# Kernel start-up reworked so that input transposes run beside the first projection, with deeper weight prefetch, packed attention score tiles and one reciprocal store

A Trainium2 kernel in Tile, reviewed for correctness before it was run.

## The reference

~~~python
import math
import jax, jax.numpy as jnp
from jax import lax
import numpy as np
D_MODEL = 1024
BATCH = 1
SEQ = 512
DEPTH = 2
N_MIXERS = 2
N_CONV_LAYERS = (DEPTH + 1) // 2
N_ATTN_LAYERS = DEPTH // 2
D_FF = 2816
CONV_WIDTH = 3
HEAD_DIM = 64
N_HEADS = D_MODEL // HEAD_DIM
DILATION_GROUPS = ((128, 1), (512, 4), (2048, 16))
N_GROUPS = len(DILATION_GROUPS)
BLOCK = 128
N_BUCKETS = 32
MAX_EXACT = N_BUCKETS // 2
MAX_DISTANCE = 2048
RMS_EPS = 1e-6
NEG_INF = -1e30
kernel_name = "hybrid_shortconv_dilated_swa_macaron"
def rmsnorm(x, g):
    xf = x.astype(jnp.float32)
    y = xf * lax.rsqrt(jnp.mean(xf * xf, axis=-1, keepdims=True) + RMS_EPS) * g.astype(jnp.float32)
    return y.astype(x.dtype)
def swiglu(h, w_in, w_out):
    gate, up = jnp.split(h @ w_in, 2, axis=-1)
    return (jax.nn.silu(gate) * up) @ w_out
def short_conv_mixer(h, w_in, w_conv, w_out):
    b_gate, c_gate, u = jnp.split(h @ w_in, 3, axis=-1)
    v = c_gate * u
    T = v.shape[1]
    vp = jnp.pad(v, ((0, 0), (CONV_WIDTH - 1, 0), (0, 0)))
    conv = sum(w_conv[lag] * vp[:, CONV_WIDTH - 1 - lag:CONV_WIDTH - 1 - lag + T]
               for lag in range(CONV_WIDTH))
    return (b_gate * conv) @ w_out
def t5_bucket(dist):
    is_small = dist < MAX_EXACT
    nf = jnp.maximum(dist, 1).astype(jnp.float32)
    large = MAX_EXACT + (jnp.log(nf / MAX_EXACT) / math.log(MAX_DISTANCE / MAX_EXACT)
                         * (N_BUCKETS - MAX_EXACT)).astype(jnp.int32)
    large = jnp.minimum(large, N_BUCKETS - 1)
    return jnp.where(is_small, dist, large)
def band_bias(rel_bias_g, dilation, n_steps):
    i = jnp.arange(BLOCK)[:, None]
    j = jnp.arange(2 * BLOCK)[None, :]
    step = BLOCK + i - j
    in_band = (step >= 0) & (step <= n_steps)
    bucket = t5_bucket(jnp.clip(step, 0, n_steps) * dilation)
    bias = rel_bias_g[bucket]
    return jnp.transpose(bias, (2, 0, 1)).astype(jnp.float32), in_band
def dilated_group(q, k, v, bias, in_band, dilation):
    B, T, H, Dh = q.shape
    span = dilation * BLOCK
    Tp = -(-T // span) * span
    L = Tp // dilation
    Lb = L // BLOCK
    def to_sub(a):
        a = jnp.pad(a, ((0, 0), (0, Tp - T), (0, 0), (0, 0))).reshape(B, L, dilation, H, Dh)
        return jnp.transpose(a, (0, 2, 1, 3, 4)).reshape(B, dilation, Lb, BLOCK, H, Dh)
    def with_prev(a):
        prev = jnp.pad(a, ((0, 0), (0, 0), (1, 0), (0, 0), (0, 0), (0, 0)))[:, :, :-1]
        return jnp.concatenate([prev, a], axis=3)
    qs = to_sub(q)
    kb = with_prev(to_sub(k))
    vb = with_prev(to_sub(v))
    logits = jnp.einsum('bsnqhd,bsnkhd->bsnhqk', qs, kb) + bias
    n_idx = jnp.arange(Lb)[:, None, None, None]
    j_idx = jnp.arange(2 * BLOCK)[None, None, None, :]
    valid = in_band[None, None] & ~((n_idx == 0) & (j_idx < BLOCK))
    logits = jnp.where(valid, logits, NEG_INF)
    m = jnp.max(logits, axis=-1, keepdims=True)
    p = jnp.exp(logits - m)
    s = jnp.sum(p, axis=-1, keepdims=True)
    o = jnp.einsum('bsnhqk,bsnkhd->bsnqhd', p, vb)
    o = o / jnp.transpose(s, (0, 1, 2, 4, 3, 5))
    lse = jnp.transpose((m + jnp.log(s))[..., 0], (0, 1, 2, 4, 3))
    def from_sub(a):
        rest = a.shape[4:]
        a = a.reshape((B, dilation, L) + rest)
        a = jnp.moveaxis(a, 1, 2).reshape((B, Tp) + rest)
        return a[:, :T]
    return from_sub(o), from_sub(lse)
def dilated_attention_mixer(h, w_qkv, q_gain, k_gain, w_out, rel_bias):
    B, T, _ = h.shape
    qkv = (h @ w_qkv).reshape(B, T, N_GROUPS, 3, N_HEADS, HEAD_DIM)
    outs, lses = [], []
    for g, (window, dilation) in enumerate(DILATION_GROUPS):
        q = rmsnorm(qkv[:, :, g, 0].astype(jnp.float32), q_gain[g]) * (HEAD_DIM ** -0.5)
        k = rmsnorm(qkv[:, :, g, 1].astype(jnp.float32), k_gain[g])
        v = qkv[:, :, g, 2].astype(jnp.float32)
        bias, in_band = band_bias(rel_bias[:, g * N_HEADS:(g + 1) * N_HEADS], dilation, window // dilation)
        o, lse = dilated_group(q, k, v, bias, in_band, dilation)
        outs.append(o)
        lses.append(lse)
    wts = jax.nn.softmax(jnp.stack(lses), axis=0)
    o = jnp.einsum('gbth,gbthd->bthd', wts, jnp.stack(outs))
    return o.reshape(B, T, N_HEADS * HEAD_DIM).astype(h.dtype) @ w_out
def setup_inputs(seed: int = 0) -> dict:
    key = jax.random.key(seed)
    ks = jax.random.split(key, 16)
    f32 = jnp.float32
    def w(k, shape, fan_in):
        return jax.random.normal(k, shape, f32) * (fan_in ** -0.5)
    def gain(k, shape):
        return 1.0 + 0.05 * jax.random.normal(k, shape, f32)
    return {
        "x": jax.random.normal(ks[0], (BATCH, SEQ, D_MODEL), f32),
        "norm_ffn1": gain(ks[1], (DEPTH, D_MODEL)),
        "ffn1_w_in": w(ks[2], (DEPTH, D_MODEL, 2 * D_FF), D_MODEL),
        "ffn1_w_out": w(ks[3], (DEPTH, D_FF, D_MODEL), D_FF),
        "norm_mix": gain(ks[4], (DEPTH, D_MODEL)),
        "conv_w_in": w(ks[5], (N_CONV_LAYERS, D_MODEL, 3 * D_MODEL), D_MODEL),
        "conv_w": w(ks[6], (N_CONV_LAYERS, CONV_WIDTH, D_MODEL), CONV_WIDTH),
        "conv_w_out": w(ks[7], (N_CONV_LAYERS, D_MODEL, D_MODEL), D_MODEL),
        "attn_w_qkv": w(ks[8], (N_ATTN_LAYERS, D_MODEL, N_GROUPS * 3 * N_HEADS * HEAD_DIM), D_MODEL),
        "attn_q_gain": gain(ks[9], (N_ATTN_LAYERS, N_GROUPS, HEAD_DIM)),
        "attn_k_gain": gain(ks[10], (N_ATTN_LAYERS, N_GROUPS, HEAD_DIM)),
        "attn_w_out": w(ks[11], (N_ATTN_LAYERS, N_HEADS * HEAD_DIM, D_MODEL), N_HEADS * HEAD_DIM),
        "rel_bias": 0.5 * jax.random.normal(ks[12], (N_BUCKETS, N_GROUPS * N_HEADS), f32),
        "norm_ffn2": gain(ks[13], (DEPTH, D_MODEL)),
        "ffn2_w_in": w(ks[14], (DEPTH, D_MODEL, 2 * D_FF), D_MODEL),
        "ffn2_w_out": w(ks[15], (DEPTH, D_FF, D_MODEL), D_FF),
    }
def reference(x, norm_ffn1, ffn1_w_in, ffn1_w_out, norm_mix, conv_w_in, conv_w, conv_w_out,
              attn_w_qkv, attn_q_gain, attn_k_gain, attn_w_out, rel_bias,
              norm_ffn2, ffn2_w_in, ffn2_w_out):
    h = x
    for i in range(DEPTH):
        h = h + 0.5 * swiglu(rmsnorm(h, norm_ffn1[i]), ffn1_w_in[i], ffn1_w_out[i])
        hn = rmsnorm(h, norm_mix[i])
        j = i // N_MIXERS
        if i % N_MIXERS == 0:
            mix = short_conv_mixer(hn, conv_w_in[j], conv_w[j], conv_w_out[j])
        else:
            mix = dilated_attention_mixer(hn, attn_w_qkv[j], attn_q_gain[j], attn_k_gain[j],
                                          attn_w_out[j], rel_bias)
        h = h + mix
        h = h + 0.5 * swiglu(rmsnorm(h, norm_ffn2[i]), ffn2_w_in[i], ffn2_w_out[i])
    return h
_drawn_inputs = setup_inputs
def setup_inputs(seed=0):
    import zlib
    import numpy as np
    out = dict(_drawn_inputs(seed))
    spreads = {}
    factors = {'attn_q_gain': 8.0, 'attn_k_gain': 8.0, 'norm_ffn2': 2.676, 'rel_bias': 2.71}
    for name, (base, spread) in spreads.items():
        noise = np.random.default_rng([zlib.crc32(name.encode()), seed]).standard_normal(out[name].shape)
        drawn = base * np.exp(spread * noise) if base else spread * noise
        out[name] = __import__('jax').numpy.asarray(drawn.astype(out[name].dtype))
    for name, factor in factors.items():
        out[name] = (out[name] * factor).astype(out[name].dtype)
    return out
~~~

## The kernel before

This version passed the check below.

Parts that the change does not touch are left out, as marked.

~~~python
import math
from contextlib import ExitStack
import numpy as np
import concourse.bass as bass
import concourse.tile as tile
from concourse import mybir
from concourse.masks import make_identity
from concourse._compat import with_exitstack
F32 = mybir.dt.float32
F32R = mybir.dt.float32r
AF = mybir.ActivationFunctionType
ALU = mybir.AluOpType
AX = mybir.AxisListType
PSUM = bass.MemoryType.PSUM
DRAM = bass.MemoryType.DRAM
P = 128
D = 1024
NC = D // P
T = 512
DFF = 2816
NF = DFF // P
HEADS = 16
HD = 64
EPS = 1e-6
MASKED = -1e30
N_BUCKETS = 32
MAX_EXACT = 16
MAX_DISTANCE = 2048
ROW_N1, ROW_NM, ROW_N2, ROW_CW, ROW_QG, ROW_KG, N_ROWS = 0, 16, 32, 48, 72, 75, 78
TUNE = dict(
    kn=3, qn=2, s=5, s2=2, e=3, en=1, b_t=4, b_pt=4, b_kh=2, b_qh=2, b_s=2,
    order="p0 p1 v0 p2 p3 v1 p4 p5 v2 p6 p7 v3",
    warm=14,
    bst=4,
)
LATE = {6: dict(en=2), 7: dict(kn=2, s=4, s2=1, e=1, en=2)}
LOAD_AHEAD = 6
SPLIT_AHEAD = 3
def bucket_of(dist):
    dist = np.asarray(dist)
    nf = np.maximum(dist, 1).astype(np.float32)
    large = MAX_EXACT + (
        np.log(nf / np.float32(MAX_EXACT))
        / np.float32(math.log(MAX_DISTANCE / MAX_EXACT))
        * np.float32(N_BUCKETS - MAX_EXACT)
    ).astype(np.int32)
    return np.where(dist < MAX_EXACT, dist, np.minimum(large, N_BUCKETS - 1))
G0_LEN = 383
GT_LEN = 255
OH_COLS = G0_LEN + 2 * GT_LEN
def one_hot():
    oh = np.zeros((N_BUCKETS + 1, OH_COLS), np.float32)
    for c in range(OH_COLS):
# ... lines 54 to 56 left out
        else:
            g = 1 + (c - G0_LEN) // GT_LEN
            diff = 127 - (c - G0_LEN) % GT_LEN
            ok, dist = diff >= 0 and (g == 1 or diff % 4 == 0), 4 * diff
        if ok:
            oh[int(bucket_of(dist)), c] = 1.0
# ... lines 63 to 66 left out
def trunk(ctx, tc, a, out):
    nc = tc.nc
    cp = ctx.enter_context(tc.tile_pool(name="cp", bufs=1))
    hp = ctx.enter_context(tc.tile_pool(name="hp", bufs=1))
    wp = ctx.enter_context(tc.tile_pool(name="wp", bufs=1))
    phase = {"dram": ctx.enter_context(tc.tile_pool(name="dram", bufs=1, space=DRAM))}
    def sb(shape, dt, tag, bufs=1):
        return phase["sb"].tile(shape, dt, tag=tag, name=tag, bufs=bufs)
    ps_pools = {
        tag: ctx.enter_context(tc.tile_pool(name=f"ps_{tag}", bufs=bufs, space=PSUM))
        for tag, bufs in (("acc", 4), ("st", 4))
    }
    def bank(tag="acc"):
        return ps_pools[tag].tile([P, T], F32, tag=tag, name=tag)
    def enter(name):
        st = ExitStack()
        phase["st"] = st
        phase["sb"] = st.enter_context(
            tc.tile_pool(name=f"sb_{name}", bufs=1, reuse_waits="tile")
        )
    def leave():
        phase["st"].close()
    nc.scalar.preload_act_table_set("sqrt_and_others")
    ident = cp.tile([P, P], F32, tag="ident", name="ident")
    make_identity(nc, ident)
    ones = cp.tile([P, P], F32R, tag="ones", name="ones")
    nc.gpsimd.memset(ones.bitcast(F32), 1.0)
    epsc = cp.tile([P, 1], F32, tag="epsc", name="epsc")
    nc.gpsimd.memset(epsc, EPS)
    par = cp.tile([P, P], F32, tag="par", name="par")
    def param_rows(parts):
        rows = cp.tile([P, P], F32, tag="rows", name="rows", bufs=2)
        nc.gpsimd.memset(rows, 0.0)
        for r0, n, e0, e1, ap in parts:
            nc.sync.dma_start(out=rows[r0 : r0 + n, e0:e1], in_=ap)
        return rows
    def param_columns(rows, r0, r1):
        pt = bank("st")
        nc.tensor.transpose(pt[:, :P], rows, ident)
        nc.vector.tensor_copy(out=par[:, r0:r1], in_=pt[:, r0:r1])
    def by_row(ap):
        return ap.rearrange("l (c p) -> (l c) p", p=P)
    def other_params():
        parts = [
            (ROW_NM, 16, 0, P, by_row(a["norm_mix"])),
            (ROW_N2, 16, 0, P, by_row(a["norm_ffn2"])),
            (ROW_CW, 24, 0, P, by_row(a["conv_w"][0])),
        ]
        for nm, r0 in (("attn_q_gain", ROW_QG), ("attn_k_gain", ROW_KG)):
            for e in range(2):
                parts.append((r0, 3, e * HD, (e + 1) * HD, a[nm][0]))
        rows = param_rows(parts)
        def finish():
            param_columns(rows, ROW_NM, N_ROWS)
            nc.vector.tensor_scalar_mul(
                par[:, ROW_QG : ROW_QG + 3], par[:, ROW_QG : ROW_QG + 3], HD ** -0.5
            )
        return finish
    items = []
    stream = {}
    def W(ap, fn):
        items.append((ap, fn))
    def F(fn):
        items.append((None, fn))
    def w_view(ap, kc0, nk, c0, ncol):
        return ap[kc0 * P : (kc0 + nk) * P, c0 : c0 + ncol].rearrange(
            "(k p) c -> p k c", p=P
        )
    def run():
        units = [it for it in items if it[0] is not None]
        raw, cut = {}, {}
        def load(n):
            if n >= len(units):
                return
            ap = units[n][0]
            t = wp.tile([P, T], F32, tag="wraw", name="wraw", bufs=LOAD_AHEAD)
            v = t.rearrange("p (k c) -> p k c", k=ap.shape[1])
            nc.sync.dma_start(out=v, in_=ap)
            raw[n] = t
        def split(n):
            if n >= len(units):
                return
            ap = units[n][0]
            t = raw.pop(n)
            wh = wp.tile([P, T], F32R, tag="wh", name="wh", bufs=SPLIT_AHEAD + 2)
            wl = wp.tile([P, T], F32R, tag="wl", name="wl", bufs=SPLIT_AHEAD + 2)
            hi = nc.scalar.copy(out=wh, in_=t)
            lo = nc.vector.tensor_tensor(
                out=wl, in0=t, in1=wh.bitcast(F32), op=ALU.subtract
            )
            if n < SPLIT_AHEAD:
                tc.keep_in_program_order(hi)
                tc.keep_in_program_order(lo)
            k = ap.shape[1]
            cut[n] = (
                wh.rearrange("p (k c) -> p k c", k=k),
                wl.rearrange("p (k c) -> p k c", k=k),
            )
        stream.update(load=load, split=split)
        n = 0
        for ap, fn in items:
            if ap is None:
                fn()
                continue
            load(n + LOAD_AHEAD - 1)
            split(n + SPLIT_AHEAD)
            fn(*cut.pop(n))
            n += 1
    def mm3(o, lh, ll, rh, rl, first, last):
        nc.tensor.matmul(o, lh, rh, start=first, stop=False)
        nc.tensor.matmul(o, lh, rl, start=False, stop=False)
        nc.tensor.matmul(o, ll, rh, start=False, stop=last)
    h = [None] * NC
    g_hi = [None] * NC
    g_lo = [None] * NC
    norm = {}
    def new_h(c):
        return sb([P, T], F32, "h", NC + 1)
    def norm_split(c, row, src):
        gain = par[:, row + c : row + c + 1]
        gh = hp.tile([P, T], F32R, tag="gh", name="gh", bufs=NC + 1)
        gl = hp.tile([P, T], F32R, tag="gl", name="gl", bufs=NC + 1)
        nc.scalar.activation(out=gh, in_=src, func=AF.Copy, scale=gain)
        nc.vector.scalar_tensor_tensor(
            out=gl, in0=src, scalar=gain, in1=gh.bitcast(F32), op0=ALU.mult, op1=ALU.subtract
        )
        g_hi[c], g_lo[c] = gh, gl
    def norm_square(c):
        sq = hp.tile([P, T], F32, tag="sq", name="sq", bufs=2)
        nc.scalar.activation(out=sq, in_=h[c], func=AF.Square)
        if c:
            nc.vector.tensor_tensor(out=sq, in0=sq, in1=norm["sum"], op=ALU.add)
        norm["sum"] = sq
    def norm_chunk(c, row):
        norm_split(c, row, h[c])
        norm_square(c)
    def norm_stats(make):
        sq = norm["sum"]
        sh = hp.tile([P, T], F32R, tag="sh", name="sh")
        sl = hp.tile([P, T], F32R, tag="sl", name="sl")
        nc.scalar.copy(out=sh, in_=sq)
        nc.vector.tensor_tensor(out=sl, in0=sq, in1=sh.bitcast(F32), op=ALU.subtract)
        ps = bank("st")
        nc.tensor.matmul(ps, ones, sh, start=True, stop=False)
        nc.tensor.matmul(ps, ones, sl, start=False, stop=True)
        make(ps)
    def make_rstd(ps):
        r = hp.tile([P, T], F32, tag="rstd", name="rstd")
        nc.scalar.activation(out=r, in_=ps, func=AF.Sqrt, scale=1.0 / D, bias=epsc)
        nc.vector.reciprocal(out=r, in_=r)
        norm["rstd"] = r
    def load_x():
        xs = {}
        def load(q):
            for j in range(2):
                t = sb([P, 2, 256], F32, "t", 8)
                nc.sync.dma_start(
                    out=t,
                    in_=a["x"][0, 2 * j * P : 2 * (j + 1) * P, q * 256 : (q + 1) * 256].rearrange(
                        "(b p) c -> p b c", p=P
                    ),
                )
                xs[q, j] = t
        rows = cp.tile([16, P], F32, tag="rows1", name="rows1")
        nc.sync.dma_start(out=rows, in_=by_row(a["norm_ffn1"]))
        for q in range(4):
            stream["load"](q)
            load(q)
        for m in range(4, LOAD_AHEAD - 1):
            stream["load"](m)
        pt = bank("st")
        for _ in range(TUNE["warm"]):
            nc.tensor.transpose(pt[:, P : 2 * P], ident, ident)
        nc.tensor.transpose(pt[:, :16], rows, ident[:16, :16])
        nc.vector.tensor_copy(out=par[:, ROW_N1 : ROW_N1 + 16], in_=pt[:, :16])
        for c in range(NC):
            pt = bank("st")
            for b in range(4):
                x = xs[c // 2, b // 2]
                nc.tensor.transpose(
                    pt[:, b * P : (b + 1) * P],
                    x[:, b % 2, (c % 2) * P : (c % 2 + 1) * P],
                    ident,
                )
            h[c] = new_h(c)
            norm_split(c, ROW_N1, pt)
            if c % 2 == 0 and c // 2 < SPLIT_AHEAD:
                stream["split"](c // 2)
            if c % 2:
                nc.vector.tensor_copy(out=h[c], in_=pt)
            else:
                nc.scalar.copy(out=h[c], in_=pt)
        for c in range(NC):
            norm_square(c)
    def proj_in(w, cols, on_done, stats):
        first = [True]
        for key, c0 in cols:
            st = {}
            for ku in range(4):
                def unit(wh, wl, ku=ku, key=key, st=st):
                    if ku == 0:
                        st["ps"] = [bank(), bank()]
                    for c in range(2):
                        for k in range(2):
                            kc = 2 * ku + k
                            mm3(
                                st["ps"][c],
                                wh[:, k, c * P : (c + 1) * P],
                                wl[:, k, c * P : (c + 1) * P],
                                g_hi[kc],
                                g_lo[kc],
                                kc == 0,
                                kc == NC - 1,
                            )
                    if ku == 3:
                        for c in range(2):
                            on_done(key, c, st["ps"][c])
                W(w_view(w, 2 * ku, 2, c0, 256), unit)
                if first[0] and ku == 2:
                    first[0] = False
                    F(stats)
    def out_units(w, src, nk, on_done, tags=("acc",) * 4):
        units = {}
        for op in range(NC // 2):
            st = {}
            for ku in range(nk // 2):
                def unit(wh, wl, ku=ku, op=op, st=st):
                    if ku == 0:
                        st["ps"] = [bank(tags[op]), bank(tags[op])]
                    for c in range(2):
                        for k in range(2):
                            kc = 2 * ku + k
                            sh, sl = src[kc]
                            mm3(
                                st["ps"][c],
                                wh[:, k, c * P : (c + 1) * P],
                                wl[:, k, c * P : (c + 1) * P],
                                sh,
                                sl,
                                kc == 0,
                                kc == nk - 1,
                            )
                    if ku == nk // 2 - 1:
                        for c in range(2):
                            on_done(2 * op + c, st["ps"][c])
                units[op, ku] = (w_view(w, 2 * ku, 2, op * 256, 256), unit)
        return units
    def proj_out(w, src, nk, on_done):
        for u in out_units(w, src, nk, on_done).values():
            W(*u)
    def residual(scale, row, keep=None):
        def done(c, ps):
            if scale == 1.0:
                nc.vector.tensor_tensor(out=h[c], in0=ps, in1=h[c], op=ALU.add)
            else:
                nc.vector.scalar_tensor_tensor(
                    out=h[c], in0=ps, scalar=scale, in1=h[c], op0=ALU.mult, op1=ALU.add
                )
            norm_chunk(c, row)
            if keep is not None:
                nc.sync.dma_start(out=keep[c], in_=h[c])
        return done
    def swiglu(w_in, w_out, done, last=False):
        hid = [None] * NF
        st = {}
        def on_done(key, c, ps):
            kind, j = key
            f = 2 * j + c
            if kind == 0:
                g = sb([P, T], F32, "t", 8)
                nc.vector.tensor_tensor(out=g, in0=ps, in1=norm["rstd"], op=ALU.mult)
                s = sb([P, T], F32, "t", 8)
                nc.scalar.activation(out=s, in_=g, func=AF.Silu)
                nc.vector.tensor_tensor(out=s, in0=s, in1=norm["rstd"], op=ALU.mult)
                st[f] = s
            else:
# ... lines 343 to 345 left out
                pl = sb([P, T], F32R, "pl", NF)
                nc.scalar.copy(out=ph, in_=p)
                nc.vector.tensor_tensor(
                    out=pl, in0=p, in1=ph.bitcast(F32), op=ALU.subtract
                )
                hid[f] = (ph, pl)
        cols = []
        for j in range(NF // 2):
            cols += [((0, j), j * 256), ((1, j), DFF + j * 256)]
        proj_in(w_in, cols, on_done, lambda: norm_stats(make_rstd))
        if not last:
            proj_out(w_out, hid, NF, done)
            return
        for half in range(2):
            fs = {}
            for kc in range(NF):
                def unit(wh, wl, kc=kc, half=half, fs=fs):
                    if kc == 0:
                        fs["ps"] = [bank("st" if half and b < 2 else "acc") for b in range(4)]
                    ph, pl = hid[kc]
                    for b in range(4):
                        s = slice(b * P, (b + 1) * P)
                        o = fs["ps"][b]
                        nc.tensor.matmul(o, ph[:, s], wh[:, 0, :], start=kc == 0, stop=False)
                        nc.tensor.matmul(o, pl[:, s], wh[:, 0, :], start=False, stop=False)
                        nc.tensor.matmul(
                            o, ph[:, s], wl[:, 0, :], start=False, stop=kc == NF - 1
                        )
                    if kc == 2:
                        fs["res"] = []
                        for b in range(4):
                            pt = bank("st")
                            for c in range(4):
                                nc.tensor.transpose(
                                    pt[:, c * P : (c + 1) * P],
                                    h[4 * half + c][:, b * P : (b + 1) * P],
                                    ident,
                                )
                            r = sb([P, T], F32, "t", 8)
                            nc.scalar.copy(out=r, in_=pt)
                            fs["res"].append(r)
                    if kc == NF - 1:
                        for b in range(4):
# ... lines 389 to 398 left out
                W(w_view(w_out, kc, 1, half * 512, 512), unit)
    def conv_mixer(w_in, w_out, done):
        y = [None] * NC
        st = {}
        def on_done(key, c, ps):
            kind, j = key
            f = 2 * j + c
# ... lines 406 to 450 left out
    def dram(name, n):
        t = phase["dram"].tile([n], F32, tag=name, name=name)
        return t
    def dap(t, off, dims):
        v = t[:]
        return bass.AP(tensor=v.tensor, offset=v.offset + off, ap=[list(d) for d in dims])
# ... lines 457 to 461 left out
    def bias_table(x):
        n0, n = (G0_LEN, 2 * GT_LEN) if x else (0, G0_LEN)
        if x == 0:
            rel["b"] = cp.tile([N_BUCKETS + 1, 3 * HEADS], F32, tag="rb", name="rb")
# ... lines 466 to 491 left out
    def attention(w_qkv, w_out, done):
        o_hi_lo = [None] * NC
        o_kept = phase["dram"].tile([NC, P, T], F32, tag="o_kept", name="o_kept")
        c = {}
        def setup():
            bo = cp.tile([P, P], F32R, tag="bo", name="bo")
            nc.gpsimd.memset(bo.bitcast(F32), 0.0)
            hi = cp.tile([P, 2], F32, tag="hi", name="hi")
# ... lines 500 to 504 left out
            half = cp.tile([P, 8], F32, tag="half", name="half")
# ... lines 506 to 529 left out
        def stats(ps):
            e2 = hp.tile([P, T], F32, tag="rstd", name="e2")
# ... lines 532 to 567 left out
        def qk_units(p, g, which):
            col = g * 3 * D + "qkv".index(which) * D + p * P
            for ku in range(2):
                def unit(wh, wl, ku=ku):
                    if ku == 0:
                        c["ps" + which, p, g] = bank()
# ... lines 574 to 594 left out
        def v12_units(qt):
            st = {}
            for kc in range(NC):
                def unit(wh, wl, kc=kc):
                    if kc == 0:
                        st["ps"] = [bank() for _ in range(4)]
# ... lines 601 to 616 left out
        def v0_units(qt):
            st = {}
            for ku in range(4):
                def unit(wh, wl, ku=ku):
                    if ku == 0:
                        st["ps"] = [bank(), bank("st")]
# ... lines 623 to 645 left out
        def k_square(p, g):
# ... lines 647 to 649 left out
            sh = hp.tile([P, T], F32R, tag="sh", name="sqh")
            sl = hp.tile([P, T], F32R, tag="sl", name="sql")
# ... lines 652 to 699 left out
        def q_split(p, g):
# ... lines 701 to 703 left out
            def ordered(t):
                return residues_of(t) if g else blocks_of(t)
            nc.scalar.activation(out=ordered(sq), in_=src, func=AF.Square)
            gain = par[:, ROW_QG + g : ROW_QG + g + 1]
            qh = sb([P, T], F32R, "qh", TUNE["b_qh"])
            ql = sb([P, T], F32R, "ql", TUNE["b_qh"])
            nc.scalar.activation(out=ordered(qh), in_=src, func=AF.Copy, scale=gain)
            qf = qh.bitcast(F32)
            for b in range(1) if g else range(4):
# ... lines 713 to 722 left out
        def q_norm(p, g):
            sq = c.pop(("sqq", p, g))
            ms = bank("st")
            for b in range(4):
                nc.tensor.matmul(
# ... lines 728 to 735 left out
                in1=c["col"][g][:, 1, :].unsqueeze(2).broadcast_to([P, 4, 2]),
                op0=ALU.mult,
                op1=ALU.add,
            )
            fq = sb([P, 8], F32, "fq", 3)
            nc.gpsimd.tensor_tensor(
                out=fq, in0=x.rearrange("p b h -> p (b h)"), in1=c["half"], op=ALU.pow
            )
            c["fq", p, g] = fq
        def scores(p, g, blocks):
            qh, ql = c["q", p, g]
            kh, kl = c["k", p, g]
            fq = c["fq", p, g]
            b0, b12 = c["bias", p]
            if blocks[0] == 0:
                c["s", p, g] = sb([P, 4, 2, 256 if g == 0 else P], F32, f"s{g}", TUNE["b_s"] if g else 2)
                c["m", p, g] = sb([P, 8], F32, f"m{g}", 2)
            s = c["s", p, g]
            m = c["m", p, g]
            evac = []
            for b in blocks:
                n = 256 if g == 0 and b else P
                if g == 0 or b % 2 == 0:
                    ps = bank("st")
                off = (b % 2) * 256 if g else 0
                o = ps[:, off : off + 2 * n].rearrange("p (h k) -> p h k", h=2)
                qs = slice(b * P, (b + 1) * P)
                ks = slice((b + 1) * P - n, (b + 1) * P)
                nc.tensor.matmul(o, qh[:, qs], kh[:, :, ks], start=True, stop=False)
                nc.tensor.matmul(o, ql[:, qs], kh[:, :, ks], start=False, stop=False)
                nc.tensor.matmul(o, qh[:, qs], kl[:, :, ks], start=False, stop=True)
                evac.append((b, n, o))
            for b, n, o in evac:
                for e in range(2):
                    nc.vector.scalar_tensor_tensor(
                        out=s[:, b, e, :n],
                        in0=o[:, e],
                        scalar=fq[:, 2 * b + e : 2 * b + e + 1],
                        in1=b12[:, g - 1, e] if g else b0[:, e, 256 - n :],
                        op0=ALU.mult,
                        op1=ALU.add,
                    )
                if g == 0:
                    nc.vector.tensor_reduce(
                        out=m[:, 2 * b : 2 * b + 2], in_=s[:, b, :, :n], axis=AX.X, op=ALU.max
                    )
            if blocks[-1] == 3:
                for kk in ("q", "k", "fq"):
                    c.pop((kk, p, g))
                if g:
                    nc.vector.tensor_reduce(
                        out=m, in_=s.rearrange("p b h k -> p (b h) k"), axis=AX.X, op=ALU.max
                    )
                else:
                    c["m0r", p] = to_residues("m0", p, m)
        def to_residues(name, p, t):
            d = dram(f"{name}_{p}", 2 * T)
            for r in range(4):
                nc.sync.dma_start(
                    out=dap(d, 2 * r, [[8, 32], [256, 4], [1, 2]]),
                    in_=t[r * 32 : (r + 1) * 32].rearrange("p (b h) -> p b h", h=2),
                )
            o = sb([P, 8], F32, name + "r", 2)
            nc.sync.dma_start(out=o, in_=dap(d, 0, [[8, P], [1, 8]]))
            return o
        def maxima(p):
            m1, m2 = c.pop(("m", p, 1)), c.pop(("m", p, 2))
            nm = sb([P, 8], F32, "nm", 2)
            nc.vector.tensor_tensor(out=nm, in0=m1, in1=m2, op=ALU.max)
            nc.vector.tensor_tensor(out=nm, in0=nm, in1=c.pop(("m0r", p)), op=ALU.max)
            nc.vector.tensor_scalar_mul(nm, nm, -1.0)
            d = dram(f"nm_{p}", 2 * T)
            nc.sync.dma_start(out=dap(d, 0, [[8, P], [1, 8]]), in_=nm)
            nm0 = sb([P, 8], F32, "nm0", 2)
            for r in range(4):
                nc.sync.dma_start(
                    out=nm0[r * 32 : (r + 1) * 32].rearrange("p (b h) -> p b h", h=2),
                    in_=dap(d, 2 * r, [[8, 32], [256, 4], [1, 2]]),
                )
            c["nm", p] = (nm0, nm, nm)
        def exps(p, g, b):
            s = c["s", p, g]
            nm = c["nm", p][g]
            if b == 0:
                c["su", p, g] = sb([P, 8], F32, f"su{g}", 2)
            su = c["su", p, g]
            n = 256 if g == 0 and b else P
            for e in range(2):
                j = 2 * b + e
                i = nc.scalar.activation(
                    out=s[:, b, e, :n], in_=s[:, b, e, :n], func=AF.Exp,
                    bias=nm[:, j : j + 1], accum_out=su[:, j : j + 1],
                )
                if p < 7:
                    tc.keep_in_program_order(i)
        def sums(p):
            s0r = to_residues("su0", p, c.pop(("su", p, 0)))
            su = c.pop(("su", p, 1))
            nc.vector.tensor_tensor(out=su, in0=su, in1=c.pop(("su", p, 2)), op=ALU.add)
            nc.vector.tensor_tensor(out=su, in0=su, in1=s0r, op=ALU.add)
            nc.vector.reciprocal(out=su, in_=su)
            d = dram(f"ri_{p}", 2 * T)
            for e in range(2):
                nc.sync.dma_start(
                    out=dap(d, e * T, [[4, P], [1, 4]]),
                    in_=su.rearrange("p (r h) -> p r h", h=2)[:, :, e],
                )
            rv = sb([P, T], F32, "rv", 2)
            for e in range(2):
                nc.sync.dma_start(
                    out=rv[e * HD : (e + 1) * HD], in_=dap(d, e * T, [[0, HD], [1, T]])
                )
            c["rv", p] = rv
        PARTS = [(0, 0), (0, 1), (0, 2), (0, 3), (1, 0), (1, 2), (2, 0), (2, 2)]
        def p_transpose(p, j):
            g, b = PARTS[j]
            s = c["s", p, g]
            todo = []
            for e in range(2):
                if g:
                    todo += [s[:, bb, e, :] for bb in (b, b + 1)]
                else:
                    todo.append(s[:, b, e, P:] if b else s[:, b, e, :P])
                    if b < 3:
                        todo.append(s[:, b + 1, e, :P])
            pt = bank("st")
            for x, src in enumerate(todo):
                nc.tensor.transpose(pt[:, x * P : (x + 1) * P], src, ident)
            n = len(todo) * P
            ph = sb([P, T], F32R, "pth", TUNE["b_pt"])
            pl = sb([P, T], F32R, "ptl", TUNE["b_pt"])
            nc.scalar.copy(out=ph[:, :n], in_=pt[:, :n])
            nc.vector.tensor_tensor(
                out=pl[:, :n], in0=pt[:, :n], in1=ph[:, :n].bitcast(F32), op=ALU.subtract
            )
            c["pt", p, j] = (n // 2, ph, pl)
        def p_v(p, j):
            g, b = PARTS[j]
            n, ph, pl = c.pop(("pt", p, j))
            if j == 0:
                c["acc", p] = [bank("st" if p == 6 else "acc") for _ in range(2)]
            acc = c["acc", p]
            for e in range(2):
                if g == 0 and b < 3:
                    v = c["v", p // 2, g, b][:, 2 * (p % 2) + e].rearrange("p x d -> p (x d)")
                    o = acc[e].rearrange("p (r y i) -> p r y i", r=4, i=32)[:, :, b : b + 2, :]
                    for x, t in enumerate((ph, pl)):
                        nc.tensor.matmul(
                            o,
                            v,
                            t[:, e * n : (e + 1) * n].rearrange("p (x r i) -> p r x i", r=4, i=32),
                            start=j == 0 and x == 0,
                            stop=False,
                            skip_group_check=True,
                        )
# ... lines 891 to 903 left out
        def output(p):
# ... lines 905 to 907 left out
            for e in range(2):
# ... lines 909 to 912 left out
                )
                nc.scalar.copy(out=t, in_=hi)
                nc.vector.tensor_tensor(out=t, in0=lo, in1=t, op=ALU.add)
            nc.vector.tensor_tensor(out=o, in0=o, in1=rv, op=ALU.mult)
            if p < 6:
                nc.sync.dma_start(out=o_kept[p], in_=o)
            else:
                o_split(p, o)
        def o_split(p, o):
            oh = hp.tile([P, T], F32R, tag="gh", name="oh", bufs=NC + 1)
            ol = hp.tile([P, T], F32R, tag="gl", name="ol", bufs=NC + 1)
            nc.scalar.copy(out=oh, in_=o)
            nc.vector.tensor_tensor(out=ol, in0=o, in1=oh.bitcast(F32), op=ALU.subtract)
            o_hi_lo[p] = (oh, ol)
        def o_reload(p):
            o = hp.tile([P, T], F32, tag="sq", name="o", bufs=2)
            nc.sync.dma_start(out=o, in_=o_kept[p])
            o_split(p, o)
        def plan_pair(p):
            tn = dict(TUNE, **LATE.get(p, {}))
            hook(max(len(units) - 1, 0), lambda: load_bias(p))
            for g in range(3):
                uk = qk_units(p, g, "k")
                uq = qk_units(p, g, "q")
                hook(uk, lambda g=g: k_square(p, g))
                hook(uk + tn["kn"], lambda g=g: k_norm(p, g))
                hook(uq, lambda g=g: q_split(p, g))
                hook(uq + tn["qn"], lambda g=g: q_norm(p, g))
                hook(uq + tn["s"], lambda g=g: scores(p, g, (0, 1)))
                hook(uq + tn["s"] + tn["s2"], lambda g=g: scores(p, g, (2, 3)))
            u = uq + tn["s"] + tn["s2"]
            hook(u, lambda: maxima(p))
            u += tn["e"]
            order = (1, 0, 2) if p == 7 else (1, 2, 0)
            for n, (g, b) in enumerate((g, b) for g in order for b in range(4)):
                hook(u + n // tn["en"], lambda g=g, b=b: exps(p, g, b))
            u += 11 // tn["en"]
            hook(u, lambda: sums(p))
            return u
        def plan_v(qt):
            v0_units(qt)
            return v12_units(qt)
        def plan_pv(p, at_t, at_pv):
            for j in range(8):
                hook(at_t[j], lambda j=j: p_transpose(p, j))
                hook(at_pv[j], lambda j=j: p_v(p, j))
            hook(at_pv[7] + (p < 7), lambda: output(p))
        ready, vend = {}, {}
        for o in TUNE["order"].split():
            i = int(o[1])
            if o[0] == "p":
# ... lines 964 to 967 left out
        for p in range(6):
            u = max(ready[p] + 1, vend[p] + 1, u)
            plan_pv(p, [u + 3 * j // 2 for j in range(8)], [u + 3 * j // 2 + 2 for j in range(8)])
            u += 12
        n = len(units)
        for p in range(6):
            hook(n - 8 + p, lambda p=p: o_reload(p))
        plan_pv(6, [n - x for x in (5, 4, 3, 3, 2, 2, 1, 1)], [n - x for x in (3, 2, 1, 1, 0, 0, -1, -1)])
        plan_pv(7, [n + j // 2 for j in range(8)], [n + 2 + j // 2 for j in range(8)])
        last = out_units(w_out, o_hi_lo, NC, done, ("acc", "st", "st", "acc"))
        first = [(op, ku) for op in range(3) for ku in range(3)]
        units += [last[x] for x in first] + [f for x, f in last.items() if x not in first]
        def reload():
            leave()
            enter("l1")
            for k in range(NC):
                h[k] = new_h(k)
                nc.sync.dma_start(out=h[k], in_=kept[k])
        hook(n + 5, reload)
        F(setup)
        for u, (ap, fn) in enumerate(units):
            W(ap, fn)
            if u == 1:
                F(lambda: norm_stats(stats))
            for f in at.pop(u, []):
                F(f)
        assert not at
    kept = phase["dram"].tile([NC, P, T], F32, tag="kept", name="kept")
    F(lambda: enter("l0"))
    F(load_x)
    late = {}
    n0 = len(items)
    swiglu(a["ffn1_w_in"][0], a["ffn1_w_out"][0], residual(0.5, ROW_NM))
    items.insert(n0 + 12, (None, lambda: late.update(f=other_params())))
    items.insert(n0 + 18, (None, lambda: late["f"]()))
    conv_mixer(a["conv_w_in"][0], a["conv_w_out"][0], residual(1.0, ROW_N2))
    swiglu(a["ffn2_w_in"][0], a["ffn2_w_out"][0], residual(0.5, ROW_N1 + NC))
    n0 = len(items)
    swiglu(a["ffn1_w_in"][1], a["ffn1_w_out"][1], residual(0.5, ROW_NM + NC, keep=kept))
    n0 += 6
    for x in range(2):
        steps = [lambda x=x: bias_table(x), lambda x=x: bias_rows(x)]
        for e in range(2):
            for g in (1, 2) if x else (0,):
                steps.append(lambda e=e, g=g: bias_store(e, g))
        for f in steps:
            items.insert(n0, (None, f))
            n0 += 1 + TUNE["bst"]
    F(leave)
    F(lambda: enter("attn"))
    attention(a["attn_w_qkv"][0], a["attn_w_out"][0], residual(1.0, ROW_N2 + NC))
    def store(b, half, t):
        nc.sync.dma_start(
            out=out[0, b * P : (b + 1) * P, half * 512 : (half + 1) * 512], in_=t
        )
    swiglu(a["ffn2_w_in"][1], a["ffn2_w_out"][1], store, last=True)
    F(leave)
    run()
_INS = [
    "x", "norm_ffn1", "ffn1_w_in", "ffn1_w_out", "norm_mix", "conv_w_in", "conv_w",
    "conv_w_out", "attn_w_qkv", "attn_q_gain", "attn_k_gain", "attn_w_out", "rel_bias",
    "norm_ffn2", "ffn2_w_in", "ffn2_w_out",
]
def build(nc, inputs):
# ... lines 1032 to 1035 left out
    for name in _INS + ["one_hot"]:
        v = arrays[f"in_{name}_dram"]
        aps[name] = nc.dram_tensor(
            f"in_{name}_dram", v.shape, mybir.dt.from_np(v.dtype), kind="ExternalInput"
        ).ap()
    out = nc.dram_tensor("out_0_dram", (1, T, D), F32, kind="ExternalOutput").ap()
# ... lines 1042 to 1052 left out
~~~

## The change

The change shortens the start of the kernel. The first weight blocks arrive on the Activation queue, and the input chunks are transposed between the matmuls of the first projection instead of all before it. Weight prefetch grows to seven blocks and the first six splits are pinned in order. In attention, the group 0 score tile is packed to 14 blocks of 128 columns to give back space, the softmax reciprocals are written head-major so that one DMA stores them, and the last head pair uses the same exp order as the others.

~~~diff
--- before.py
+++ after.py
@@ -29,14 +29,15 @@
 ROW_N1, ROW_NM, ROW_N2, ROW_CW, ROW_QG, ROW_KG, N_ROWS = 0, 16, 32, 48, 72, 75, 78
 TUNE = dict(
     kn=3, qn=2, s=5, s2=2, e=3, en=1, b_t=4, b_pt=4, b_kh=2, b_qh=2, b_s=2,
     order="p0 p1 v0 p2 p3 v1 p4 p5 v2 p6 p7 v3",
-    warm=14,
+    warm=12,
     bst=4,
 )
 LATE = {6: dict(en=2), 7: dict(kn=2, s=4, s2=1, e=1, en=2)}
-LOAD_AHEAD = 6
+LOAD_AHEAD = 7
 SPLIT_AHEAD = 3
+START_SPLITS = 6
 def bucket_of(dist):
     dist = np.asarray(dist)
     nf = np.maximum(dist, 1).astype(np.float32)
     large = MAX_EXACT + (
@@ -85,9 +86,8 @@
             tc.tile_pool(name=f"sb_{name}", bufs=1, reuse_waits="tile")
         )
     def leave():
         phase["st"].close()
-    nc.scalar.preload_act_table_set("sqrt_and_others")
     ident = cp.tile([P, P], F32, tag="ident", name="ident")
     make_identity(nc, ident)
     ones = cp.tile([P, P], F32R, tag="ones", name="ones")
     nc.gpsimd.memset(ones.bitcast(F32), 1.0)
@@ -134,15 +134,15 @@
         )
     def run():
         units = [it for it in items if it[0] is not None]
         raw, cut = {}, {}
-        def load(n):
+        def load(n, eng=nc.sync):
             if n >= len(units):
                 return
             ap = units[n][0]
             t = wp.tile([P, T], F32, tag="wraw", name="wraw", bufs=LOAD_AHEAD)
             v = t.rearrange("p (k c) -> p k c", k=ap.shape[1])
-            nc.sync.dma_start(out=v, in_=ap)
+            eng.dma_start(out=v, in_=ap)
             raw[n] = t
         def split(n):
             if n >= len(units):
                 return
@@ -153,9 +153,9 @@
             hi = nc.scalar.copy(out=wh, in_=t)
             lo = nc.vector.tensor_tensor(
                 out=wl, in0=t, in1=wh.bitcast(F32), op=ALU.subtract
             )
-            if n < SPLIT_AHEAD:
+            if n < START_SPLITS:
                 tc.keep_in_program_order(hi)
                 tc.keep_in_program_order(lo)
             k = ap.shape[1]
             cut[n] = (
@@ -168,9 +168,10 @@
             if ap is None:
                 fn()
                 continue
             load(n + LOAD_AHEAD - 1)
-            split(n + SPLIT_AHEAD)
+            if n + SPLIT_AHEAD >= START_SPLITS:
+                split(n + SPLIT_AHEAD)
             fn(*cut.pop(n))
             n += 1
     def mm3(o, lh, ll, rh, rl, first, last):
         nc.tensor.matmul(o, lh, rh, start=first, stop=False)
@@ -227,47 +228,60 @@
                     ),
                 )
                 xs[q, j] = t
         rows = cp.tile([16, P], F32, tag="rows1", name="rows1")
-        nc.sync.dma_start(out=rows, in_=by_row(a["norm_ffn1"]))
+        nc.scalar.dma_start(out=rows, in_=by_row(a["norm_ffn1"]))
+        for m in range(2):
+            stream["load"](m, nc.scalar)
+        nc.scalar.preload_act_table_set("sqrt_and_others")
         for q in range(4):
-            stream["load"](q)
             load(q)
-        for m in range(4, LOAD_AHEAD - 1):
+            if q:
+                stream["load"](q + 1)
+        for m in range(5, LOAD_AHEAD - 1):
             stream["load"](m)
         pt = bank("st")
         for _ in range(TUNE["warm"]):
             nc.tensor.transpose(pt[:, P : 2 * P], ident, ident)
         nc.tensor.transpose(pt[:, :16], rows, ident[:16, :16])
         nc.vector.tensor_copy(out=par[:, ROW_N1 : ROW_N1 + 16], in_=pt[:, :16])
-        for c in range(NC):
-            pt = bank("st")
-            for b in range(4):
-                x = xs[c // 2, b // 2]
-                nc.tensor.transpose(
-                    pt[:, b * P : (b + 1) * P],
-                    x[:, b % 2, (c % 2) * P : (c % 2 + 1) * P],
-                    ident,
-                )
-            h[c] = new_h(c)
-            norm_split(c, ROW_N1, pt)
-            if c % 2 == 0 and c // 2 < SPLIT_AHEAD:
-                stream["split"](c // 2)
-            if c % 2:
-                nc.vector.tensor_copy(out=h[c], in_=pt)
-            else:
-                nc.scalar.copy(out=h[c], in_=pt)
-        for c in range(NC):
-            norm_square(c)
-    def proj_in(w, cols, on_done, stats):
+        def chunks(q):
+            for c in (2 * q, 2 * q + 1):
+                pt = bank("st")
+                for b in range(4):
+                    x = xs[q, b // 2]
+                    i = nc.tensor.transpose(
+                        pt[:, b * P : (b + 1) * P],
+                        x[:, b % 2, (c % 2) * P : (c % 2 + 1) * P],
+                        ident,
+                    )
+                    if q:
+                        tc.keep_in_program_order(i)
+                h[c] = new_h(c)
+                norm_split(c, ROW_N1, pt)
+                if c % 2 == 0:
+                    stream["split"](q)
+                if c % 2:
+                    nc.vector.tensor_copy(out=h[c], in_=pt)
+                else:
+                    nc.scalar.copy(out=h[c], in_=pt)
+            if q == 3:
+                for m in range(4, START_SPLITS):
+                    stream["split"](m)
+                for c in range(NC):
+                    norm_square(c)
+        return chunks
+    def proj_in(w, cols, on_done, stats, beside=None):
         first = [True]
         for key, c0 in cols:
             st = {}
             for ku in range(4):
-                def unit(wh, wl, ku=ku, key=key, st=st):
+                def unit(wh, wl, ku=ku, key=key, st=st, beside=first[0] and beside):
                     if ku == 0:
                         st["ps"] = [bank(), bank()]
                     for c in range(2):
+                        if c and beside:
+                            beside(ku + 1)
                         for k in range(2):
                             kc = 2 * ku + k
                             mm3(
                                 st["ps"][c],
@@ -325,9 +339,9 @@
             norm_chunk(c, row)
             if keep is not None:
                 nc.sync.dma_start(out=keep[c], in_=h[c])
         return done
-    def swiglu(w_in, w_out, done, last=False):
+    def swiglu(w_in, w_out, done, last=False, beside=None):
         hid = [None] * NF
         st = {}
         def on_done(key, c, ps):
             kind, j = key
@@ -351,9 +365,9 @@
                 hid[f] = (ph, pl)
         cols = []
         for j in range(NF // 2):
             cols += [((0, j), j * 256), ((1, j), DFF + j * 256)]
-        proj_in(w_in, cols, on_done, lambda: norm_stats(make_rstd))
+        proj_in(w_in, cols, on_done, lambda: norm_stats(make_rstd), beside)
         if not last:
             proj_out(w_out, hid, NF, done)
             return
         for half in range(2):
@@ -741,17 +755,23 @@
             nc.gpsimd.tensor_tensor(
                 out=fq, in0=x.rearrange("p b h -> p (b h)"), in1=c["half"], op=ALU.pow
             )
             c["fq", p, g] = fq
+        def s_block(p, g, b):
+            s = c["s", p, g]
+            if g == 0 and b:
+                s = s[:, 4 * b - 2 : 4 * b + 2, :]
+            else:
+                s = s[:, 2 * b : 2 * b + 2, :]
+            return s.rearrange("p (h x) k -> p h (x k)", h=2)
         def scores(p, g, blocks):
             qh, ql = c["q", p, g]
             kh, kl = c["k", p, g]
             fq = c["fq", p, g]
             b0, b12 = c["bias", p]
             if blocks[0] == 0:
-                c["s", p, g] = sb([P, 4, 2, 256 if g == 0 else P], F32, f"s{g}", TUNE["b_s"] if g else 2)
+                c["s", p, g] = sb([P, 8 if g else 14, P], F32, f"s{g}", TUNE["b_s"])
                 c["m", p, g] = sb([P, 8], F32, f"m{g}", 2)
-            s = c["s", p, g]
             m = c["m", p, g]
             evac = []
             for b in blocks:
                 n = 256 if g == 0 and b else P
@@ -765,27 +785,28 @@
                 nc.tensor.matmul(o, ql[:, qs], kh[:, :, ks], start=False, stop=False)
                 nc.tensor.matmul(o, qh[:, qs], kl[:, :, ks], start=False, stop=True)
                 evac.append((b, n, o))
             for b, n, o in evac:
+                s = s_block(p, g, b)
                 for e in range(2):
                     nc.vector.scalar_tensor_tensor(
-                        out=s[:, b, e, :n],
+                        out=s[:, e],
                         in0=o[:, e],
                         scalar=fq[:, 2 * b + e : 2 * b + e + 1],
                         in1=b12[:, g - 1, e] if g else b0[:, e, 256 - n :],
                         op0=ALU.mult,
                         op1=ALU.add,
                     )
                 if g == 0:
                     nc.vector.tensor_reduce(
-                        out=m[:, 2 * b : 2 * b + 2], in_=s[:, b, :, :n], axis=AX.X, op=ALU.max
+                        out=m[:, 2 * b : 2 * b + 2], in_=s, axis=AX.X, op=ALU.max
                     )
             if blocks[-1] == 3:
                 for kk in ("q", "k", "fq"):
                     c.pop((kk, p, g))
                 if g:
                     nc.vector.tensor_reduce(
-                        out=m, in_=s.rearrange("p b h k -> p (b h) k"), axis=AX.X, op=ALU.max
+                        out=m, in_=c["s", p, g], axis=AX.X, op=ALU.max
                     )
                 else:
                     c["m0r", p] = to_residues("m0", p, m)
         def to_residues(name, p, t):
@@ -813,34 +834,30 @@
                     in_=dap(d, 2 * r, [[8, 32], [256, 4], [1, 2]]),
                 )
             c["nm", p] = (nm0, nm, nm)
         def exps(p, g, b):
-            s = c["s", p, g]
+            s = s_block(p, g, b)
             nm = c["nm", p][g]
             if b == 0:
                 c["su", p, g] = sb([P, 8], F32, f"su{g}", 2)
             su = c["su", p, g]
-            n = 256 if g == 0 and b else P
             for e in range(2):
                 j = 2 * b + e
-                i = nc.scalar.activation(
-                    out=s[:, b, e, :n], in_=s[:, b, e, :n], func=AF.Exp,
-                    bias=nm[:, j : j + 1], accum_out=su[:, j : j + 1],
-                )
-                if p < 7:
-                    tc.keep_in_program_order(i)
+                tc.keep_in_program_order(
+                    nc.scalar.activation(
+                        out=s[:, e], in_=s[:, e], func=AF.Exp,
+                        bias=nm[:, j : j + 1], accum_out=su[:, j : j + 1],
+                    )
+                )
         def sums(p):
             s0r = to_residues("su0", p, c.pop(("su", p, 0)))
             su = c.pop(("su", p, 1))
             nc.vector.tensor_tensor(out=su, in0=su, in1=c.pop(("su", p, 2)), op=ALU.add)
             nc.vector.tensor_tensor(out=su, in0=su, in1=s0r, op=ALU.add)
-            nc.vector.reciprocal(out=su, in_=su)
+            ri = sb([P, 2, 4], F32, "ri", 2)
+            nc.vector.reciprocal(out=ri, in_=su.rearrange("p (r h) -> p h r", h=2))
             d = dram(f"ri_{p}", 2 * T)
-            for e in range(2):
-                nc.sync.dma_start(
-                    out=dap(d, e * T, [[4, P], [1, 4]]),
-                    in_=su.rearrange("p (r h) -> p r h", h=2)[:, :, e],
-                )
+            nc.sync.dma_start(out=dap(d, 0, [[4, P], [T, 2], [1, 4]]), in_=ri)
             rv = sb([P, T], F32, "rv", 2)
             for e in range(2):
                 nc.sync.dma_start(
                     out=rv[e * HD : (e + 1) * HD], in_=dap(d, e * T, [[0, HD], [1, T]])
@@ -848,17 +865,16 @@
             c["rv", p] = rv
         PARTS = [(0, 0), (0, 1), (0, 2), (0, 3), (1, 0), (1, 2), (2, 0), (2, 2)]
         def p_transpose(p, j):
             g, b = PARTS[j]
-            s = c["s", p, g]
             todo = []
             for e in range(2):
                 if g:
-                    todo += [s[:, bb, e, :] for bb in (b, b + 1)]
+                    todo += [s_block(p, g, bb)[:, e] for bb in (b, b + 1)]
                 else:
-                    todo.append(s[:, b, e, P:] if b else s[:, b, e, :P])
+                    todo.append(s_block(p, g, b)[:, e, -P:])
                     if b < 3:
-                        todo.append(s[:, b + 1, e, :P])
+                        todo.append(s_block(p, g, b + 1)[:, e, :P])
             pt = bank("st")
             for x, src in enumerate(todo):
                 nc.tensor.transpose(pt[:, x * P : (x + 1) * P], src, ident)
             n = len(todo) * P
@@ -942,10 +958,9 @@
                 hook(uq + tn["s"] + tn["s2"], lambda g=g: scores(p, g, (2, 3)))
             u = uq + tn["s"] + tn["s2"]
             hook(u, lambda: maxima(p))
             u += tn["e"]
-            order = (1, 0, 2) if p == 7 else (1, 2, 0)
-            for n, (g, b) in enumerate((g, b) for g in order for b in range(4)):
+            for n, (g, b) in enumerate((g, b) for g in (1, 2, 0) for b in range(4)):
                 hook(u + n // tn["en"], lambda g=g, b=b: exps(p, g, b))
             u += 11 // tn["en"]
             hook(u, lambda: sums(p))
             return u
@@ -993,12 +1008,16 @@
                 F(f)
         assert not at
     kept = phase["dram"].tile([NC, P, T], F32, tag="kept", name="kept")
     F(lambda: enter("l0"))
-    F(load_x)
     late = {}
+    F(lambda: late.update(x=load_x()))
+    F(lambda: late["x"](0))
     n0 = len(items)
-    swiglu(a["ffn1_w_in"][0], a["ffn1_w_out"][0], residual(0.5, ROW_NM))
+    swiglu(
+        a["ffn1_w_in"][0], a["ffn1_w_out"][0], residual(0.5, ROW_NM),
+        beside=lambda q: late["x"](q),
+    )
     items.insert(n0 + 12, (None, lambda: late.update(f=other_params())))
     items.insert(n0 + 18, (None, lambda: late["f"]()))
     conv_mixer(a["conv_w_in"][0], a["conv_w_out"][0], residual(1.0, ROW_N2))
     swiglu(a["ffn2_w_in"][0], a["ffn2_w_out"][0], residual(0.5, ROW_N1 + NC))
~~~

## The check

The check is the build for the chip, then a run in the instruction-level simulator with its race detector on. The run must end, and the outputs must be finite and agree with the reference within bounds. The ways it can end:

A. it passes
B. a data race: two accesses to the same memory (SBUF, PSUM or DRAM) that nothing orders, a PSUM bank conflict among them
C. a semaphore race: a wait that different increments can meet, or an increment or clear that is not ordered with a wait and can change what the wait sees
D. deadlock or hang: instructions wait on each other for ever, whether the build finds the cycle, the simulator stops, or the run times out
E. NaN or inf turns up in an output or on the way
F. wrong values: finite, but they differ from the reference by more than the check allows
G. a read of memory that was never written or still holds another tile's data, or an access out of bounds
H. the build refuses the kernel: no space, an operand or instruction that the hardware rules do not allow, or a check of the builder such as low-precision accumulation
I. the chip stops the program with an error

## The review, before the run

**Order of input chunks.** `beside=first[0] and beside` is evaluated when each unit is defined. It is therefore live for ku 0, 1 and 2 of the first column block and false from ku 3 on.
- Unit ku reads `g_hi[2*ku]` and `g_hi[2*ku+1]`, which `chunks(ku)` makes. `chunks(0)` is an item before unit 0, and `beside(ku + 1)` runs inside unit ku, so each chunk precedes its reader.
- `norm_square` for all eight chunks runs in unit 2. `F(stats)` follows unit 2, so `norm["sum"]` is complete.
- `n0` is still taken just before `swiglu`, so the inserted items keep their places.

**Splits.** Splits 0 to 3 come from `chunks`, and 4 and 5 from q == 3. The run loop starts at n = 3 with split 6, so there is no gap and no double pop. Unit n finds `cut[n]` each time.

**Slots of wh/wl.** There are `SPLIT_AHEAD + 2` = 5. Split 5, in the middle of unit 2, takes the slot of split 0, whose matmuls all lie in unit 0. Split 6, at the start of unit 3, takes the slot of split 1, which unit 1 finished. Every reuse has its last reader earlier in program order, so pinning ACT, DVE and PE instructions closes no cycle.

**Slots of wraw.** There are 7. Loads 0 to 5 are issued in `load_x` and load 6 at unit 0. Load 7, at unit 1, needs split 0 done. Load 8, at unit 2, needs split 1, made in unit 0. Load 9 needs split 2, made in unit 1. All are earlier.

**Other start-up buffers.** Eight x tiles fill tag "t" (8 slots). The next "t" writer shown is `on_done` after unit 3, by when all transposes are issued. `gh`, `gl` and `h` hold 8 of 9 slots.

**PSUM.** The interleaved transposes write "st" banks, while the open accumulation groups sit in "acc" banks. The Trainium skill's PSUM page says that a starting matmul clears the bits of its own bank only, so the partial sums survive. Each `pt` has all its readers before the next chunk, and 4 "st" slots suffice.

**Packed scores.** Group 0 uses blocks 0:2, 2:6, 6:10 and 10:14, exactly 14 with no overlap. In `"p (h x) k -> p h (x k)"`, x and k are contiguous. Groups 1 and 2 use 2b:2b+2, so the reduce over `c["s", p, g]` gives column 2b+h as before. `[:, e, -P:]` picks the whole of block 0 and the upper half of the others, matching the old `P:` and `:P`. It relies on NumPy-like negative slices.

**Reciprocals.** `su` column 2r+h goes to `ri[p, h, r]`. The DMA pattern `[[4, P], [T, 2], [1, 4]]` puts it at 4p + hT + r, the same address as the two old stores. The `rv` reads touch the same DRAM tile and are tracked.

**Last pair.** With `LATE[7]` the exps fall at n−7 to n−2, and the first `p_transpose(7, …)` is at n. The order (1, 2, 0) is complete in time. Pinning these exps follows program order.

**Queues.** Loads 0 and 1 and the norm rows move to ACT. Tile generates the semaphores, and later reuse of those slots waits for the split reads.

**Least trusted: SBUF space.** In the swiglu phases wp is 34 KiB, hp about 46 KiB, and h + t + ph + pl = 18 + 16 + 44 + 44 = 122 KiB (taking `ph` with NF slots like `pl`). That is 202 KiB plus roughly 4 KiB of constants. The Trainium skill's SBUF page gives about 208 KiB usable, so it fits narrowly unless unseen tags of the convolution add more. In attention, +2 KiB for `wraw` is paid for by 2 × 1 KiB from `s0`, leaving only 64 bytes for `ri`.

**Numerics.** No arithmetic changes except the layout of the reciprocal's output.

Chances: A 83%, B 2%, C 1%, D 4%, E 1%, F 2%, G 1%, H 6%, I 0%.

Forecast: A

## The result

The version passed the check. It also gave the right result on a Trainium2 chip.

## Which parts matter

Each of these was run through the same check:

- the change without its part at lines 780 to 830 (from `out=m[:, 2 * b : 2 * b + 2], in_=s[:, b, :, :n], axis=AX.X, op=ALU.max`) of the kernel before: was refused by the build ("IndexError: too many indices for AP: access pattern is 3-dimensional, but 4 were indexed /   line 1045, in trunk: run() /   line 169, in run: fn()")

## Why

The version passed, and the chip gave the right result. The account below is read from the code. One run with a part left out adds to it.

**Chunks before their readers.** Unit ku reads `g_hi[kc]` for `kc = 2 * ku + k`, which `chunks(ku)` makes. `F(lambda: late["x"](0))` stands before unit 0. `beside(ku + 1)` runs inside unit ku, before its second half.
- The default argument `beside=first[0] and beside` is fixed when each unit is defined. It is live for ku 0, 1 and 2 and false at ku 3, because `first[0] = False` has run by then.
- A value looked up later would already be false for every unit, and chunks 1 to 3 would never be made (not run).

**Each split made once.** `chunks(0)` to `chunks(3)` make splits 0 to 3, and `range(4, START_SPLITS)` adds 4 and 5. The guard `if n + SPLIT_AHEAD >= START_SPLITS` makes the loop begin with split 6 at n = 3. Without the guard, split 3 would be taken at n = 0, and the `raw.pop(n)` in `chunks(3)` would find no key (not run).

**Slots.** `wh` and `wl` have `SPLIT_AHEAD + 2` = 5 slots.
- Split 5 sits in unit 2 and takes the slot of split 0, last read in unit 0.
- Split 6 takes that of split 1, last read in unit 1.

`wraw` has 7 slots, and `load(n + LOAD_AHEAD - 1)` at unit n reuses the slot of load n − 1. The split that frees it is earlier in the code each time: split 0 before unit 0, splits 1 to 3 in units 0 to 2, and splits 4 and 5 also in unit 2. So, for these slots, the pinned instructions wait only for earlier ones. Making all six splits before unit 0 would have put split 5 ahead of the matmuls that free its slot; the outcome of that is not shown.

**PSUM.** The interleaved transposes write `pt = bank("st")`, while the open groups hold `[bank(), bank()]` from "acc". Each tile is `[P, T]` in F32, one whole 2 KiB bank, so a transpose cannot clear the bits of an open partial sum.

**Packed scores.** Group 0 occupies blocks 0:2, 2:6, 6:10 and 10:14, which is exactly 14 without overlap. `scores`, `exps` and `p_transpose` all address through `s_block`, so writer and readers agree.
- The group reduce over `c["s", p, g]` sees index 2b + h, the order that `fq` and `nm` use.
- The run without the part at lines 780 to 830 was refused with "too many indices for AP: access pattern is 3-dimensional, but 4 were indexed". The old index `s[:, b, :, :n]` no longer fits what `s_block` returns. In code order that index, in the group 0 maximum, is the first to fail, so the run shows only that this reader must change with the layout; it does not reach the group reduce or `exps`. An offset slip inside `s_block`, such as `4 * b` for `4 * b - 2`, would not be caught by that rank check (not run).

**Reciprocals.** `"p (r h) -> p h r"` puts su column 2r + h at `ri[p, h, r]`. The pattern `[[4, P], [T, 2], [1, 4]]` stores it at 4p + hT + r, the address the two old stores used. Keeping the old column order in `ri` would have mixed heads and residues with finite values (not run).

**Not settled.** The free SBUF is known only to be enough, since the build accepted the kernel. The place of the last pair's exps depends partly on lines left out. No run isolates the start-up changes, and no time is shown.

## On a chip

The simulator pass left open whether the silicon would agree, and the stated result closes that: the version was also right on a Trainium2 chip. Whether the start is faster rests on nothing shown. The Trainium skill's DMA page says that issuing DMAs from several engines at once saves only the sequencer's issue time, since all run on the same 16 engines.

## The review in hindsight

The forecast of A was right. The deciding step was counting each reuse against its last reader: "Every reuse has its last reader earlier in program order, so pinning ACT, DVE and PE instructions closes no cycle." Together with the trace of `beside=first[0] and beside`, it closed two failures that the new start-up order could have caused, a deadlock over slots and a chunk read before it was made.

The address check of `s_block` and of the `ri` store also held. The largest doubt, SBUF space at 6%, was fairly named: the estimate came to about 206 of 208 KiB and could not be finished from the printed lines.

One step claims more than the lines printed support. "With `LATE[7]` the exps fall at n−7 to n−2" needs the value that `qk_units` returns and the loop over `TUNE["order"]`, both partly left out, and the review did not say so.

## What to carry to other kernels

When work is moved from a prologue into the bodies of later steps, list for each step what it reads and where that is now made, and check when captured conditions are evaluated. For each pinned instruction that reuses a slot, find the last reader of the old tile and confirm that it is earlier in the code. When a tile's layout changes, map every reader's index to the new one: an index with too many dimensions was refused by the build in the run with a part left out, but a wrong offset of the right rank need not be.
